# A change to a kernel

A Trainium2 kernel in Tile. Each change is traced through the code before it is run; then its result is given, and at the end why.

## The inputs

From the reference program:

~~~python
D_MODEL = 1024
BATCH = 1
SEQ = 512
DEPTH = 2
GRID_W = 64
CTX_LEN = 256
HEAD_DIM = 64
ROPE_BASE = 10000.0
NORM_EPS = 1e-6
NEG_INF = -1e30
Q_BLOCK = 128
DIFF_HEADS = 4
DIFF_WIDTH = DIFF_HEADS * 2 * HEAD_DIM
NA_HEADS = 8
NA_WIDTH = NA_HEADS * HEAD_DIM
NA_MAX_ROWS = 8
NA_COLS = 16
AB_Q_COLS = DIFF_WIDTH + NA_WIDTH
AB_IN = 3 * DIFF_WIDTH + 3 * NA_WIDTH
AB_OUT = DIFF_WIDTH + NA_WIDTH
GQA_HEADS = 16
GQA_KV_HEADS = 4
GQA_GROUP = GQA_HEADS // GQA_KV_HEADS
SWA_WINDOW = 128
C_Q_COLS = GQA_HEADS * HEAD_DIM
C_KV_COLS = GQA_KV_HEADS * HEAD_DIM
C_IN = C_Q_COLS + 2 * C_KV_COLS
FFN_HIDDEN = (8 * D_MODEL + 3 * 256 - 1) // (3 * 256) * 256
N_EVEN = (DEPTH + 1) // 2
N_ODD = DEPTH // 2
kernel_name = "hybrid_diffattn_natten_swa_prefix_trunk"
_drawn_inputs = setup_inputs
def setup_inputs(seed: int = 0) -> dict:
    key = jax.random.key(seed)
    ks = jax.random.split(key, 19)
    nrm = lambda k, shape, std: jax.random.normal(k, shape, jnp.float32) * std
    D = D_MODEL
    return {
        'x': nrm(ks[0], (BATCH, SEQ, D), 1.0),
        'c': nrm(ks[1], (BATCH, D), 1.0),
        'ctx': nrm(ks[2], (BATCH, CTX_LEN, D), 1.0),
        'c_ctx': nrm(ks[3], (D,), 1.0),
        'ada_w': nrm(ks[4], (DEPTH, D, 6 * D), 0.5 * D ** -0.5),
        'ada_b': nrm(ks[5], (DEPTH, 6 * D), 0.02),
        'norm_g': 1.0 + nrm(ks[6], (DEPTH, 2, D), 0.01),
        'w_in_ab': nrm(ks[7], (N_EVEN, D, AB_IN), D ** -0.5),
        'w_out_ab': nrm(ks[8], (N_EVEN, AB_OUT, D), AB_OUT ** -0.5),
        'diff_lambda': nrm(ks[9], (N_EVEN, 4, HEAD_DIM), 0.1),
        'diff_sub_g': 1.0 + nrm(ks[10], (N_EVEN, 2 * HEAD_DIM), 0.01),
        'na_rpb': nrm(ks[11], (N_EVEN, NA_HEADS, 2 * NA_MAX_ROWS - 1, 2 * NA_COLS - 1), 0.1),
        'w_in_c': nrm(ks[12], (N_ODD, D, C_IN), D ** -0.5),
        'w_out_c': nrm(ks[13], (N_ODD, C_Q_COLS, D), C_Q_COLS ** -0.5),
        'attn_sinks': nrm(ks[14], (N_ODD, GQA_HEADS), 0.5),
        'ffn_w1': nrm(ks[15], (DEPTH, D, FFN_HIDDEN), D ** -0.5),
        'ffn_w3': nrm(ks[16], (DEPTH, D, FFN_HIDDEN), D ** -0.5),
        'ffn_w2': nrm(ks[17], (DEPTH, FFN_HIDDEN, D), FFN_HIDDEN ** -0.5),
        'final_g': 1.0 + nrm(ks[18], (D,), 0.01),
    }
def setup_inputs(seed=0):
    import zlib
    import numpy as np
    out = dict(_drawn_inputs(seed))
    spreads = {}
    factors = {'norm_g': 8.0,
     'diff_lambda': 8.0,
     'diff_sub_g': 21.95,
     'na_rpb': 8.0,
     'attn_sinks': 8.0,
     'final_g': 32.686}
    for name, (base, spread) in spreads.items():
        noise = np.random.default_rng([zlib.crc32(name.encode()), seed]).standard_normal(out[name].shape)
        drawn = base * np.exp(spread * noise) if base else spread * noise
        out[name] = jnp.asarray(drawn.astype(out[name].dtype))
    for name, factor in factors.items():
        out[name] = (out[name] * factor).astype(out[name].dtype)
    return out
~~~

## The kernel

This version passes the check below. Parts that the changes do not touch are left out, as marked.

~~~python
from contextlib import ExitStack, nullcontext
import concourse.bass as bass
import concourse.tile as tile
from concourse import mybir
from concourse._compat import with_exitstack
from concourse.masks import make_identity
F32 = mybir.dt.float32
F32R = mybir.dt.float32r
AF = mybir.ActivationFunctionType
ALU = mybir.AluOpType
AX = mybir.AxisListType
PSUM = bass.MemoryType.PSUM
P = 128
D = 1024
KT = D // P
NX = 512
NC = 256
NT = NX + NC
ROWS = 8
COLS = 64
HID = 2816
HT = HID // P
EPS = 1e-6
# ... lines 24 to 26 left out
def f32(ap):
    return ap.bitcast(F32)
# ... lines 29 to 56 left out
):
    nc = tc.nc
    const = ctx.enter_context(tc.tile_pool(name="const", bufs=1, reuse_waits="tile"))
    wpool = ctx.enter_context(tc.tile_pool(name="wpool", bufs=3, reuse_waits="tile"))
# ... lines 61 to 64 left out
    by_hand = ExitStack()
    by_hand.enter_context(tc.manual_schedule(engines={ENG.PE, ENG.DVE, ENG.Activation, ENG.Pool, ENG.SP}))
# ... lines 67 to 72 left out
    xr = [res_tile() for _ in range(KT)]
# ... lines 74 to 78 left out
    ones = const.tile([P, P], F32, name="ones")
    nc.vector.memset(ones, 1.0)
    epst = const.tile([P, 1], F32, name="epst")
# ... lines 82 to 93 left out
    mod = [const.tile([P, 6, 2, KT], F32, name=f"mod{l}") for l in range(2)]
    amod = [const.tile([P, 2, 2, KT], F32, name=f"amod{l}") for l in range(2)]
# ... lines 96 to 100 left out
        def add(self, src, kind="w", eng=None):
# ... lines 102 to 107 left out
            raw = self.pools["raw"]().tile([P, 1024], F32, tag="raw", name="raw")
            nc.sync.dma_start(raw if len(src.shape) == 2 else raw.rearrange("p (a n) -> p a n", a=src.shape[1]), src)
            return raw
        def request(self, upto):
            while len(self.raws) < min(upto, len(self.items)):
                src, kind, _ = self.items[len(self.raws)]
                if kind == "made":
                    self.raws.append([self.load(z) for z in src])
                    continue
                pool, tag = (self.pools["ada"], "ada") if kind == "ada" and self.pools.get("ada") else (wpool, "raw")
                raw = pool.tile([P, 1024], F32, tag=tag, name="raw")
                nc.sync.dma_start(raw, src)
                self.raws.append(raw)
# ... lines 121 to 144 left out
        def next(self, ahead=2, more=0):
            self.make(self.at + 1 + ahead)
            self.request(len(self.loaded) + more if more else min(self.at + 4, len(self.loaded) + 3))
            self.at += 1
            return self.loaded[self.at - 1]
        def part_tiles(self):
            pool = self.pools["parts"]()
            return [pool.tile([P, 1024], F32R, tag=z, name=z) for z in ("wh", "wl")]
# ... lines 153 to 158 left out
    S = Stream()
    def split(hi, lo, src, scale=1.0):
        nc.scalar.activation(hi, src, AF.Copy, scale=scale)
        return nc.vector.tensor_sub(lo, src, f32(hi))
    def split_by_dma(hi, lo, src):
        nc.scalar.activation(lo, src, AF.Copy, scale=-1.0)
        nc.gpsimd.dma_start(f32(lo), src, accum_op=ALU.add)
        nc.scalar.copy(hi, src)
    def mm3(ps, wh, wl, xh, xl, n=KT):
        for k in range(n):
            nc.tensor.matmul(ps, wh(k), xh(k), start=k == 0, stop=False)
            nc.tensor.matmul(ps, wh(k), xl(k), start=False, stop=False)
            end = nc.tensor.matmul(ps, wl(k), xh(k), start=False, stop=k == n - 1)
        return end
    def keep_busy(ps, n, after=None):
        for _ in range(n):
# ... lines 175 to 179 left out
    before = [None]
    def wo_slices(t, i):
        return [(lambda k, v=z.rearrange("p (i k m) -> p i k m", i=2, m=P)[:, i]: v[:, k, :]) for z in t]
# ... lines 183 to 190 left out
    def ada_out(sb, psum, pieces):
        pt = psum()
# ... lines 193 to 215 left out
        nc.vector.scalar_tensor_tensor(junk, raw, 1.0, cs[0], op0=ALU.mult, op1=ALU.mult, accum_out=col[:, 0])
        nc.vector.scalar_tensor_tensor(junk, raw, 1.0, cs[1], op0=ALU.mult, op1=ALU.mult, accum_out=col[:, 1])
# ... lines 218 to 220 left out
    class PoolMap:
        def __init__(self, **tags):
            self.tags = tags
        def tile(self, shape, dtype, tag, name, **kw):
            pool, t, bufs = self.tags[tag]
            return pool.tile(shape, dtype, tag=t, name=name, bufs=bufs)
    def act_tables(name, after):
        with tc.issue_after(after.ins):
            return nc.scalar.preload_act_table_set(name)
# ... lines 230 to 234 left out
    def rstd_of(ps, accs, dim, pool):
        n = accs[0].shape[-1]
        for i, a in enumerate(accs):
            nc.tensor.matmul(ps[:, 0:n], ones, a, start=i == 0, stop=i == len(accs) - 1)
        return rstd_from(ps, n, dim, pool)
    def rstd_from(ps, n, dim, pool):
        v = pool.tile([P, n], F32, tag="ns_v", name="ns_v")
        y = pool.tile([P, n], F32, tag="ns_y", name="ns_y")
        t = pool.tile([P, n], F32, tag="ns_t", name="ns_t")
        nc.scalar.activation(t, ps[:, 0:n], AF.Ln, bias=epst, scale=1.0 / dim)
        nc.vector.tensor_scalar(v, ps[:, 0:n], 1.0 / dim, EPS, op0=ALU.mult, op1=ALU.add)
        nc.scalar.activation(y, t, AF.Exp, scale=-0.5)
# ... lines 247 to 250 left out
    def sq_sum(xs, pool, apart=False):
        n = xs[0].shape[-1]
        accs = [pool.tile([P, n], F32, tag=f"ns_a{e}", name="ns_a") for e in range(2)]
        for k, xk in enumerate(xs):
            e = int(k in (1, 3, 5))
            if k < 2:
                nc.scalar.activation(accs[e], xk, AF.Square)
                continue
            sq = pool.tile([P, n], F32, tag="ns_s", name="ns_s", bufs=2)
            nc.scalar.activation(sq, xk, AF.Square)
            if apart and k == KT - 1:
                return accs + [sq]
            if e:
                nc.gpsimd.tensor_add(accs[e], accs[e], sq)
            else:
                nc.vector.tensor_add(accs[e], accs[e], sq)
        return accs
    hb = [hpool.tile([P, 2, NT], F32R, name=f"hb{k}") for k in range(KT)]
    hx, hc = [t[:, :, 0:NX] for t in hb], [t[:, :, NX:NT] for t in hb]
    def h_make(k, h, xk, r, l, i, v, pool):
        n = h.shape[-1]
        t = pool.tile([P, n], F32, tag="ns_h", name="ns_h", bufs=2)
        b = mod[l][:, 3 * i, v, k : k + 1]
        nc.vector.scalar_tensor_tensor(t, xk, amod[l][:, i, v, k : k + 1], r, op0=ALU.mult, op1=ALU.mult)
        act = nc.scalar.activation(h[:, 0, :], t, AF.Identity, bias=b, scale=1.0)
        h_made.append((act, nc.vector.scalar_tensor_tensor(h[:, 1, :], t, b, f32(h[:, 0, :]), op0=ALU.add, op1=ALU.subtract)))
        return act
    xh = lambda k: hx[k][:, 0, :]
    xl = lambda k: hx[k][:, 1, :]
    ch = lambda k: hc[k][:, 0, :]
    cl = lambda k: hc[k][:, 1, :]
# ... lines 282 to 295 left out
    def rope_of(ps, pool, t=None):
        if t is None:
            t = pool.tile([P, NX], F32, tag="rt", name="rt", bufs=2)
        u = pool.tile([P, NX], F32, tag="ru", name="ru", bufs=1)
        nc.vector.stream_shuffle(u, ps, mask=SWAP16)
# ... lines 301 to 304 left out
    def unbroken(products):
        last = None
        for f in products:
            with tc.issue_after(last.ins) if last else nullcontext(), tc.high_priority() if last else nullcontext():
                last = f()
# ... lines 310 to 328 left out
    def v_group(ps, g, w):
        for j in range(2):
            tt = 2 * g + j
            for k in range(KT):
                wh, wl = w[k // 4][0](k % 4), w[k // 4][1](k % 4)
# ... lines 334 to 358 left out
    def half(t, i):
        return t[:, 512 * i : 512 * i + 512]
    def pair_weights(l, p, pool):
        state = []
        def fn(raw):
            if raw:
                (a11, a12), (a21, a22) = ([half(z, i) for i in range(2)] for z in raw)
                sums = [pool.tile([P, 1024], F32, tag="sum", name="sum") for _ in range(2)]
                (s1, s3), (s2, s4) = ([half(z, i) for i in range(2)] for z in sums)
                def ready(n):
# ... lines 369 to 385 left out
        hi, lo = S.part_tiles()
# ... lines 387 to 408 left out
    def pair_weights0(p):
        raws, done = [], []
# ... lines 411 to 424 left out
                hi, lo = [small_parts[0].tile([P, 512], F32R, tag=t, name=t) for t in ("wh", "wl")]
# ... lines 426 to 434 left out
        hi, lo = S.part_tiles()
# ... lines 436 to 439 left out
        hi, lo = t[:, 0:1024], t[:, 1024:2048]
# ... lines 441 to 444 left out
        hi, lo = S.part_tiles()
# ... lines 446 to 489 left out
    with ExitStack() as st:
        sps = st.enter_context(tc.tile_pool(name="a_s", bufs=2, space=PSUM, reuse_waits="tile"))
        lin = st.enter_context(tc.tile_pool(name="a_lin", bufs=2, space=PSUM, reuse_waits="tile"))
        tps = st.enter_context(tc.tile_pool(name="a_t", bufs=2, space=PSUM, reuse_waits="tile"))
        linp = lambda: lin.tile([P, NX], F32, tag="lin", name="lin")
        tp = lambda shape=(P, 512): tps.tile(list(shape), F32, tag="t", name="t")
# ... lines 496 to 505 left out
        sp = st.enter_context(tc.tile_pool(name="a_stack", bufs=2, reuse_waits="tile"))
        rp = st.enter_context(tc.tile_pool(name="a_rope", bufs=1, reuse_waits="tile"))
        rbuf = rp.tile([P, 2 * NX], F32, name="rbuf")
        rt = [rbuf[:, 0:NX], rbuf[:, NX : 2 * NX]]
        def qk_tiles(u):
# ... lines 511 to 514 left out
            if u < 4:
                units[u]["k2"] = sp.tile([P, 2, NT], F32R, tag="k2", name="k2", bufs=1)
        def qk_x(u, key, ps):
            col = NC + 64 if key == "q" and u >= 4 else NC
            scale = -0.125 if key == "q" else 1.0
# ... lines 520 to 523 left out
        def qk_c(u, key, w):
            wh, wl = w
# ... lines 526 to 533 left out
        with ExitStack() as s0:
            p0 = s0.enter_context(tc.tile_pool(name="p0", bufs=1, reuse_waits="tile"))
# ... lines 536 to 546 left out
                    t = z.tile([P, 1024], F32, tag="raw" if z is wpool else "ada", name="raw")
# ... lines 548 to 551 left out
                raw = wpool.tile([P, 1024], F32, tag="raw", name="raw")
# ... lines 553 to 585 left out
                sb = p0.tile([P, NX], F32, tag="ns_t", name="ada_acc")[:, 0:256]
# ... lines 587 to 602 left out
                return [pool.tile([P, 1024], F32R, tag=t, name=t) for t in ("wh", "wl")] + [raw]
# ... lines 604 to 676 left out
            t = p0.tile([P, NX], F32, tag="ns_v", name="ns_a")
            accs = [t[:, NC * e : NC * e + NC] for e in range(2)]
            def c_sq(k):
# ... lines 680 to 682 left out
                sq = p0.tile([P, NX], F32, tag="ns_s", name="ns_s", bufs=2)[:, 0:NC]
# ... lines 684 to 725 left out
            nct = lambda tag: p0.tile([P, NX], F32, tag=tag, name=tag, bufs=2 if tag == "ns_s" else 1)[:, 0:NC]
# ... lines 727 to 729 left out
            rus = [rp.tile([P, NX], F32, tag="ru", name="ru", bufs=1), p0.tile([P, NX], F32, tag="ns_s", name="ru", bufs=2)]
# ... lines 731 to 739 left out
                t = p0.tile([P, NC], F32, tag="ns_h", name="ns_h", bufs=2)
# ... lines 741 to 754 left out
            for k in range(KT):
                for ps, w in ((pck, wk), (pcq, wq)):
                    wh, wl = (z.rearrange("p (k m) -> p k m", m=P)[:, k, :] for z in w[0:2])
# ... lines 758 to 773 left out
            lamt = p0.tile([P, 2 * NC], F32, tag="ns_s", name="lamt", bufs=2)[:, 0:NC].rearrange("p (a d) -> p a d", d=64)
            nc.gpsimd.dma_start(lamt, lam4)
            lprod = p0.tile([P, NX], F32, tag="ns_v", name="lprod")[:, 0:P].rearrange("p (a d) -> p a d", d=64)
# ... lines 777 to 800 left out
            def f(g):
                if g == 0:
                    d["w"] = vload()
                    vunits[u] = sp.tile([P, 6, 256], F32, tag="v", name="v")
                ps = linp().rearrange("p (t c) -> p t c", t=2)
                v_group(ps, g, d["w"])
                nc.scalar.copy(vunits[u][:, 2 * g : 2 * g + 2, :], ps)
# ... lines 808 to 810 left out
        def softmax_ctx(u):
            s = sp2((P, 2, 2, 256))
            if u < 4:
                q, k1, k2 = (units[u][z] for z in ("q", "k", "k2"))
# ... lines 815 to 838 left out
            return ap.tile([P, *n, P], F32, tag="pt", name="pt", bufs=1)
        turned = {}
        def diff_steps(u):
            at = ap.tile([P, NT], F32, tag="at", name="at")
            vc = slice((u % 2) * P, (u % 2) * P + P)
            steps = []
            def x_step(i):
                d = {}
                def a():
                    q, k1, k2 = (units[u][z] for z in ("q", "k", "k2"))
# ... lines 849 to 864 left out
                def b():
# ... lines 866 to 868 left out
                    pt = turned["d"]
# ... lines 870 to 891 left out
            def cb():
# ... lines 893 to 897 left out
                pt = pt_tile(4).rearrange("p (a b) c -> p a (b c)", b=2)
# ... lines 899 to 903 left out
                sq = ap.tile([P, NT], F32, tag="p", name="sn_q", bufs=5)
# ... lines 905 to 927 left out
        def na_steps(u):
            at = ap.tile([P, NT], F32, tag="at", name="at")
            hv = [slice(64 * (2 * (u % 2) + c), 64 * (2 * (u % 2) + c) + 64) for c in range(2)]
            steps = []
            def x_step(j):
# ... lines 933 to 938 left out
                def a():
                    qh, kh = heads_of(u)
                    ql = [lambda a, t=t: t[:, a, NC + P * j : NC + P * (j + 1)] for t in qh]
                    bias = nbs[j % 2]
# ... lines 943 to 964 left out
                def b():
# ... lines 966 to 968 left out
                    pt = turned["n"]
# ... lines 970 to 1025 left out
            def f(s_, k):
                if (s_, k) == (2, 0):
                    load_rows([tables, rbuf])
                junk = rp.tile([P, NX], F32, tag="ru", name="junk", bufs=1).bitcast(mybir.dt.bfloat16)
                raw = S.next()
                if s_ < 5:
                    return ada_rows(0, s_, k, [tables, rbuf], raw, junk)
                with tc.issue_after(last_sum[0].ins):
                    ada_rows(0, s_, k, [tables, rbuf], raw, junk)
# ... lines 1035 to 1047 left out
            def f():
                if m < KT - 1:
                    raw = ap.tile([P, NT], F32, tag="p", name="ar", bufs=5)
                    nc.sync.dma_start(raw, aT_dram[m])
                    parts = [(0, COLS, NC)]
                else:
                    raw = att0[m]
                    parts = [(0, COLS - 8, NC + 64), (COLS - 8, COLS, NC)]
                for c0, c1, a in parts:
                    z = [hx[m][:, i, :].rearrange("p (r c) -> p r c", r=ROWS)[:, :, c0:c1] for i in range(2)]
                    src = raw[:, a : a + ROWS * (c1 - c0)].rearrange("p (c r) -> p r c", r=ROWS)
                    nc.scalar.copy(z[0], src)
                    nc.vector.tensor_sub(z[1], src, f32(z[0]))
                split(hc[m][:, 0, :], hc[m][:, 1, :], raw[:, 0:NC])
            return f
        def wo_chunk(m, w, which, k0):
            wh, wl = wo_slices(w, m % 2)
# ... lines 1065 to 1080 left out
            def f():
                w = S.next()
                for m in (2 * t, 2 * t + 1):
                    wo_chunk(m, w, "x", 0)
                    wo_chunk(m, w, "c", 0)
# ... lines 1086 to 1114 left out
        held = []
# ... lines 1116 to 1124 left out
        nmap = PoolMap(
            ns_a0=(ap, "at", 2), ns_a1=(ap, "at", 2), ns_s=(ap, "p", 5), ns_h=(ap, "p", 5),
            ns_v=(ap, "at", 2), ns_y=(ap, "at", 2), ns_t=(ap, "p", 5),
# ... lines 1128 to 1134 left out
        nmap = PoolMap(
            ns_a0=(sp, "k1", 2), ns_a1=(sp, "k1", 2), ns_s=(sp, "v", 2), ns_h=(sp, "q", 2),
            ns_v=(sp, "k1", 2), ns_y=(sp, "k2", 1), ns_t=(sp, "v", 2),
# ... lines 1138 to 1142 left out
    with ExitStack() as st:
        H = NT // 2
        fp = st.enter_context(tc.tile_pool(name="f_work", bufs=1, reuse_waits="tile"))
        small_parts.append(st.enter_context(tc.tile_pool(name="f_parts", bufs=1, reuse_waits="tile")))
# ... lines 1147 to 1163 left out
        class Carve:
            def __init__(self, places):
                sq = [2, 3]
                self.places = places
                self.tags = dict(ns_a0=[0], ns_a1=[1], ns_s=sq, ns_h=sq, ns_v=[4], ns_y=[5], ns_t=[0])
            def tile(self, shape, dtype, tag, name, **kw):
                turn = self.tags[tag]
                turn.append(turn.pop(0))
                return self.places[turn[-1]]
# ... lines 1173 to 1247 left out
        def seven(c, u, first=lambda: None, late=False):
            def product(name, part):
                ps = fps()[:, 0:H]
                wh, wl = (wslice(z) for z in part)
# ... lines 1252 to 1292 left out
        def down(js, count):
            n = 1024 // len(js)
            for it in range(len(js)):
                hi, lo = S.next(S.fitting(3, 3), 1)
                for m0 in range(it * n // P, (it + 1) * n // P, 2):
                    ps = [(fps(), fps()[:, 0:NC]) for _ in range(2)]
                    for a, j in enumerate(js):
                        for i in range(2):
                            w = slice(n * a + (m0 + i) * P - n * it, n * a + (m0 + i + 1) * P - n * it)
# ... lines 1302 to 1307 left out
        def down_last(js):
            w = [S.next(3 - i, 1) for i in range(4)]
            part = lambda i, m: [z[:, m * P : (m + 1) * P] for z in w[i]]
            ps = [fps() for _ in range(KT)]
            for i in range(2):
                for m in range(KT):
                    mm_down(ps[m], *part(i, m), js[i], 0, i == 0, False)
            for m in range(KT):
                for i in (2, 3):
                    mm_down(ps[m], *part(i, m), js[i], 0, False, i == 3)
                to_residual(m, ps[m], 0)
            for m in range(KT):
                ps = fps()[:, 0:NC]
                for i in range(4):
                    mm_down(ps, *part(i, m), js[i], 1, i == 0, i == 3)
# ... lines 1323 to 1326 left out
            sums = [spool0[0][:, NC * i : NC * i + NC] for i in range(2)]
            c_sums.extend(sq_sum(cr, Carve(sums + [q[:, NC * i : NC * i + NC] for i in range(2)])))
        rows(4, h_made[-1][1])
        for n, sg in enumerate(supers0):
            for p in sg:
# ... lines 1332 to 1340 left out
                else:
# ... lines 1342 to 1350 left out
                    z, u = z_tile(), s_tile()
                    mul = lambda i, y: nc.vector.tensor_mul(c[i], y, c[i])
                    end = seven([z[:, 0], z[:, 1], u, z[:, 0]], u, lambda: mul(0, z[:, 0]))
                    mul(3, z[:, 0])
                    mul(1, z[:, 1])
                    mul(2, u)
                    g_made[:] = [nc.scalar.copy(g[:, 0, :], q), nc.vector.tensor_sub(g[:, 1, :], q, f32(g[:, 0, :]))]
                    end = g_made[1]
                    gt[2 * p], gt[2 * p + 1] = g[:, :, 0:NT], g[:, :, NT : 2 * NT]
                    rows(1 if p < 9 else 0, end)
# ... lines 1361 to 1366 stand in the diff
        tps = st.enter_context(tc.tile_pool(name="g_t", bufs=3, space=PSUM, reuse_waits="tile"))
        npool = st.enter_context(tc.tile_pool(name="g_norm", bufs=1, reuse_waits="tile"))
        kp = st.enter_context(tc.tile_pool(name="g_kv", bufs=1, reuse_waits="tile"))
        gp = st.enter_context(tc.tile_pool(name="g_work", bufs=2, reuse_waits="tile"))
        linp = lambda: lin.tile([P, NX], F32, tag="lin", name="lin")
        tp = lambda shape=(P, 512): tps.tile(list(shape), F32, tag="t", name="t")
        XC = NC + 2
        gm = kp.tile([P, 2, 642], F32, name="gm")
        gm0 = kp.tile([P, 2, 514], F32, name="gm0")
        k1 = kp.tile([P, 2, 2, NT + 2], F32R, name="gk1")
        k2 = kp.tile([P, 2, 2, NT + 2], F32R, name="gk2")
# ... lines 1378 to 1387 left out
        def q_tile(m):
            qs[m] = gp.tile([P, 2, NX], F32R, tag="gq", name="gq", bufs=4)
            return qs[m]
        def k_x(i, w):
            ps = tp()
            mm3(ps, *w, xh, xl)
            evac_whole(k1[:, i], XC, NX, rope_of(ps, gp), 1.0)
        def k_c(i, w):
            ps = tp()
            mm3(ps[:, 0:NC], *w, ch, cl)
            evac_whole(k1[:, i], 2, NC, ps[:, 0:NC], 1.0)
            swap_halves(k2[:, i], k1[:, i])
        def v_part(g, w):
            ps = tp((P, 2, 256))
            v_group(ps, g, w)
            nc.scalar.copy(v[:, 2 * g : 2 * g + 2, :], ps)
        cmap = PoolMap(ns_v=(gp, "p", 5), ns_y=(gp, "p", 5), ns_t=(gp, "p", 5), ns_h=(gp, "p", 5))
        qs = {}
        w0 = [wslice(t) for t in S.next()]
        k_x(0, w0)
        r = rstd_of(linp(), c_sums, D, cmap)
        for k in range(KT):
            h_make(k, hc[k], cr[k], r, 1, 0, 1, cmap)
        wv = [tuple(wslice(t, 256) for t in S.next(1 - i)) for i in range(2)]
# ... lines 1412 to 1414 left out
        ps = tp()
        mm3(ps, *[wslice(t) for t in S.next()], xh, xl)
        evac_whole(q_tile(0), 0, NX, rope_of(ps, gp), -0.125)
        w1_ = [wslice(t) for t in S.next()]
# ... lines 1419 to 1422 left out
        def att(m):
            if m < 4:
                return hc[2 * m], hc[2 * m + 1]
            return [hx[m][:, i, :].rearrange("p (a n) -> p a n", a=2) for i in range(2)]
# ... lines 1427 to 1430 left out
        jobs, filler, turned = [], [], [None]
        now = [0]
        s_of, p_of, rs_of, mx_of = {}, {}, {}, {}
        x1 = {}
# ... lines 1435 to 1440 left out
        def score_products(n):
# ... lines 1442 to 1444 left out
            keys = (k2, k1) if j else (k1, k2)
            s_of[n] = [sps.tile([P, 1024], F32, tag="s", name="s") for _ in range(2)]
            for o, k in ((512 - XC, slice(0, XC)), (512, slice(XC + lo * P, XC + hi * P + P))):
                for z, (a, b) in enumerate(((0, 0), (0, 1), (1, 0))):
                    for c in range(2):
                        r = slice(64 * c, 64 * c + 64)
                        nc.tensor.matmul(
                            s_of[n][c][:, o : o + k.stop - k.start], qs[m][r, a, i * P : (i + 1) * P],
                            keys[c][r, side, b, k], start=z == 0, stop=z == 2,
                        )
        def masked(n):
            m, i = divmod(n, 4)
            rs_of[n], mx_of[n] = (gp.tile([P, 2], F32, tag=z, name=z, bufs=4) for z in ("rs", "mx"))
            for c in range(2):
                sv = s_of[n][c][:, 512 - XC : 512 - XC + width(n)]
                nc.vector.tensor_tensor_reduce(
                    out=sv, in0=sv, in1=(gm0 if i == 0 else gm)[:, c, 0 : width(n)], op0=ALU.add, op1=ALU.min,
                    scale=1.0, scalar=snk[:, 2 * m + c : 2 * m + c + 1], accum_out=mx_of[n][:, c : c + 1],
                )
        def powers(n, c):
            p = gp.tile([P, 642], F32, tag="p", name="p", bufs=5)
            nc.scalar.activation(
                p[:, 0 : width(n)], s_of[n][c][:, 512 - XC : 512 - XC + width(n)], AF.Exp,
                bias=mx_of[n][:, c : c + 1], scale=-1.0, accum_out=rs_of[n][:, c : c + 1],
            )
            p_of[n, c] = p
        def divided(n):
            nc.vector.reciprocal(rs_of[n], rs_of[n])
            for c in range(2):
                z = p_of[n, c][:, 2 : width(n)]
                nc.gpsimd.tensor_scalar(z, z, rs_of[n][:, c : c + 1], 1.0, op0=ALU.mult, op1=ALU.mult)
        def turn_products(n):
            if n % 2 == 0:
                turned[0] = gp.tile([P, 2, 10, P], F32, tag="pt", name="pt", bufs=1)
            ts = [tp((P, 4, P)) for _ in range(2)]
# ... lines 1480 to 1482 left out
            if width(n) > XC + 2 * P:
                ts.append(tp((P, 4, P)))
# ... lines 1485 to 1487 left out
        def turn_copy(n, ts, c, copy):
            pt, h = turned[0], n % 2
            if c == 2:
                if len(ts) == 3:
                    copy(pt[:, :, 5 * h + 4, :], ts[2][:, 0:2, :])
            elif n % 4 == 0:
                copy(
                    pt[:, c, 0:6, :].rearrange("p (a b) n -> p a b n", b=3)[:, :, 0:2, :],
                    ts[c].rearrange("p (a b) n -> p a b n", b=2),
                )
            else:
                copy(pt[:, c, 5 * h : 5 * h + 4, :], ts[c])
        def value_products(n):
            m, i = divmod(n, 4)
            i, kv, pt, o, both = i + 1, m // 2, turned[0], tp(), slice(0, 2 * P)
            def term(k, z, cols):
                return (lambda c: v[:, k, 64 * kv : 64 * kv + 64], lambda c: pt[:, c, z, :], cols)
            values(o, [
                term(0, slice(0, 6, 5), both),
                *([term(i, 2, slice(0, P))] if i > 1 else []),
                term(1 + i, slice(3, 8, 4), both),
                term(2 + i, slice(4, 9, 4), both),
                *([term(3 + i, 9, slice(P, 2 * P))] if i < 3 else []),
# ... lines 1511 to 1525 stand in the diff
            t = gp.tile([P, NX], F32, tag="rt", name="rt", bufs=2)
            nc.scalar.copy(t, ps)
            def rope():
                u = gp.tile([P, NX], F32, tag="ru", name="ru", bufs=1)
                nc.vector.stream_shuffle(u, t, mask=SWAP16)
                nc.vector.tensor_mul(t, t, cost)
                nc.gpsimd.tensor_mul(u, u, sint)
                nc.gpsimd.tensor_add(t, t, u)
                q = q_tile(m)
                jobs.append((
                    1, now[0] + 2, 0.75, lambda: nc.scalar.activation(q[:, 0, :], t, AF.Copy, scale=-0.125),
                    lambda: nc.vector.scalar_tensor_tensor(q[:, 1, :], t, -0.125, f32(q[:, 0, :]), op0=ALU.mult, op1=ALU.subtract),
                ))
            jobs.append((0, now[0] + 1, 1.43, lambda: None, rope))
            to_make()
        def q_products(m):
            d = {}
            def f(z):
                k, part = divmod(z, 3)
                if z == 0:
                    d["w"], d["ps"] = [wslice(t) for t in S.next(0)], linp()
                wh, wl = d["w"]
                nc.tensor.matmul(d["ps"], (wl if part == 2 else wh)(k), (xl if part == 1 else xh)(k), start=z == 0, stop=z == 23)
                if z == 23:
                    q_end(m, d["ps"])
            return [lambda z=z: f(z) for z in range(24)]
        def residual(m, cs, ps):
# ... lines 1553 to 1604 stand in the diff
                    jobs.remove(job)
                    picked.append(job)
                    job[3]()
            if 0 < n <= last:
                divided(n - 1)
            if n < last:
                score_products(n)
                masked(n)
            if not odd and 4 <= n <= last:
                dst, o = value_products(n - 4)
# ... lines 1615 to 1622 stand in the diff
            if n < last:
                powers(n, 0)
            if not odd and 4 <= n <= last:
                nc.scalar.copy(dst[0], o)
                nc.vector.tensor_sub(dst[1], o, f32(dst[0]))
            if n < last:
                powers(n, 1)
            if ts:
                if odd:
                    turn_copy(n - 2, ts, 1, scalar_copy if n < last else vector_copy)
                else:
                    turn_copy(n - 2, ts, 0, scalar_copy)
                    turn_copy(n - 2, ts, 1, vector_copy)
                turn_copy(n - 2, ts, 2, scalar_copy)
# ... lines 1637 to 1692 stand in the diff
        fp = st.enter_context(tc.tile_pool(name="h_work", bufs=1, reuse_waits="tile"))
        npool = PoolMap(
            ns_a0=(fp, "s", 2), ns_a1=(fp, "s", 2), ns_s=(fp, "q", 2), ns_h=(fp, "q", 2),
            ns_v=(fp, "s", 2), ns_y=(fp, "s", 2), ns_t=(fp, "s4", 1),
        )
        wmore = st.enter_context(tc.tile_pool(name="h_parts", bufs=3, reuse_waits="tile"))
        rmore = st.enter_context(tc.tile_pool(name="h_raw", bufs=1, reuse_waits="tile"))
        spool.append(st.enter_context(tc.tile_pool(name="h_sums", bufs=2, reuse_waits="tile")))
        S.pools["parts"] = Turns(wmore, wmore, wmore, wpool, wpool, wpool)
        S.pools["raw"] = Turns(rmore, wpool, wpool, wpool)
# ... lines 1703 to 1706 left out
        sums = {}
        def token_sums():
            full = []
            for k in range(0, KT // 2, 2):
                t = f32(g_tile()).rearrange("p a (b n) -> p a b n", b=2)
                for b in range(2):
                    for i in range(2):
                        h = hx[k + b + 4 * i]
                        nc.vector.tensor_add(t[:, b, i, :], f32(h[:, 0, :]), f32(h[:, 1, :]))
                    full.append(t[:, b])
            for k, t in enumerate(full):
                b11, b12, b21, b22 = (t[:, i, c] for i in range(2) for c in halves)
                z = spool[0].tile([P, 1024], F32, tag="sum", name="sum")
                z = [half(z, i) for i in range(2)]
                t1, t2, t3, t4 = (z[i][:, c] for i in range(2) for c in halves)
                nc.vector.tensor_sub(t1, b11, b12)
                nc.vector.scalar_tensor_tensor(t2, t1, -1.0, b22, op0=ALU.mult, op1=ALU.subtract)
# ... lines 1724 to 1726 left out
                for i, (na, nb) in enumerate((("t1", "t2"), ("t3", "t4"))):
                    if i:
                        both = fp.tile([P, 2, 2, H], F32R, tag=f"ts{k}", name="ts")
                        split(both[:, :, 0, :], both[:, :, 1, :], z[i].rearrange("p (a n) -> p a n", a=2))
                        sums[na, k], sums[nb, k] = both[:, 0], both[:, 1]
                    else:
                        for q, nm in enumerate((na, nb)):
                            sums[nm, k] = hc[4 * q + k]
                            split(sums[nm, k][:, 0, :], sums[nm, k][:, 1, :], z[i][:, halves[q]])
                sums["b11", k] = hx[k][:, :, halves[0]]
                sums["b21", k] = hx[k + 4][:, :, halves[0]]
                sums["b22", k] = hx[k + 4][:, :, halves[1]]
        gt = {}
        def plain_pair(p):
            g = g_tile()
            for j in (2 * p, 2 * p + 1):
                ps = [fps() for _ in range(2)]
                if j:
                    w = []
                    for i in range(2):
                        w.append([wslice(z) for z in S.next()])
# ... lines 1748 to 1759 stand in the diff
                gt[j] = g[:, :, NX * (j % 2) : NX * (j % 2) + NX]
                split(gt[j][:, 0, :], gt[j][:, 1, :], s)
        def seven():
            def product(name, part, ps=None):
                ps = fps()[:, 0:H] if ps is None else ps
                wh, wl = (wslice(z) for z in part)
                for k in range(4):
                    b = sums[name, k]
                    nc.tensor.matmul(ps, wh(k), b[:, 0, :], start=k == 0, stop=False)
                    nc.tensor.matmul(ps, wh(k), b[:, 1, :], start=False, stop=False)
                    nc.tensor.matmul(ps, wl(k), b[:, 0, :], start=False, stop=k == 3)
                return ps
            def two(*names, ps=(None, None)):
                t = S.next(4, 3)
                return [product(nm, [half(z, i) for z in t], ps[i]) for i, nm in enumerate(names)]
# ... lines 1775 to 1778 left out
            nc.scalar.copy(s, p1)
# ... lines 1780 to 1782 left out
            g2, _ = two("t2", "b22", ps=(None, r3))
            nc.vector.tensor_add(c[0], g2, s)
            nc.vector.tensor_add(c[1], g1, c[0])
            nc.vector.scalar_tensor_tensor(
                q[:, 2 * H : 4 * H].rearrange("p (a n) -> p a n", a=2), g3.unsqueeze(1).to_broadcast([P, 2, H]), -1.0,
                q[:, 0 : 2 * H].rearrange("p (a n) -> p a n", a=2), op0=ALU.mult, op1=ALU.subtract,
# ... lines 1789 to 1804 left out
        def to_residual(m, ps, c):
            return nc.vector.scalar_tensor_tensor(x1[m][:, c], ps, mod[1][:, 5, 0, m : m + 1], x1[m][:, c], op0=ALU.mult, op1=ALU.add)
        def down(js):
            for i in range(2):
                ps = [fps() for _ in range(4)]
                for n, j in enumerate(js):
                    if n % 2 == 0:
                        hi, lo = S.next(4, 3)
                    for m in range(4):
                        c = slice(512 * (n % 2) + P * m, 512 * (n % 2) + P * m + P)
# ... lines 1815 to 1818 left out
                for m in range(4):
                    to_residual(4 * i + m, ps[m], slice(0, NX))
        fo, gains = [], []
        def norm_tiles(i):
            a = (spool[0], "sum", 2) if i else (fp, "s", 2)
            return PoolMap(ns_a0=a, ns_a1=a, ns_s=(fp, "q", 2), ns_v=(fp, "s", 2), ns_y=a, ns_t=(fp, "s4", 1))
        def final_norm(i):
            c = halves[i]
            pool = norm_tiles(i)
            sq = sq_sum([x1[k][:, c] for k in range(KT)], pool, apart=i == 1)
# ... lines 1829 to 1866 left out
def _layout(i):
# ... lines 1868 to 1903 left out
    key = [np.concatenate([np.arange(128), np.arange(384, 512)])] + [np.arange(128 * j, 256 + 128 * j) for j in range(3)]
    nb = np.full((4, 4, P, 2, 256), NEG, f)
    for j in range(4):
        cq, rq = tok[j] // ROWS, tok[j] % ROWS
        ck, rk = key[j] // ROWS, key[j] % ROWS
        cs = np.clip(cq - 8, 0, COLS - 16)
# ... lines 1910 to 1956 left out
~~~

## The check

Each version is built for the chip and then run in the instruction-level simulator with its race detector on. The run must end, and the outputs must be finite and agree with the reference within bounds. A version can fail by a data race, a semaphore race, a deadlock, NaN or inf, wrong values, a read of memory that it has not written, or a refusal by the build. The simulator fills memory that was never written with NaN and refuses most reads of bytes that still belong to an earlier tile. Tile gives a tile its slot at its first write; tiles of one tag take their slots in the order in which the code first writes them, while other ready work may be reordered; a deadlock over slots is found when the kernel is built.

## Change 1, to the kernel above

~~~diff
--- before.py
+++ after.py
@@ -1361,6 +1361,7 @@
         while ada_raw:
             rows(1, end)
         down_last(hidden(supers0[-1]))
+    by_hand = ExitStack()
     with ExitStack() as st:
         sps = st.enter_context(tc.tile_pool(name="g_s", bufs=2, space=PSUM, reuse_waits="tile"))
         lin = st.enter_context(tc.tile_pool(name="g_lin", bufs=1, space=PSUM, reuse_waits="tile"))
@@ -1511,15 +1512,15 @@
                 term(1, slice(1, 7, 5), both),
             ])
             return [z[:, i // 2, :] for z in att(m)], o[:, both]
-        def to_make():
+        def to_make(place=None, ready=0):
             n = len(S.loaded)
             S.request(n + 3)
             raw = S.raws[n][:, :]
-            hi, lo = (wpool.tile([P, 1024], F32R, tag=z, name=z) for z in ("wh", "wl"))
+            hi, lo = place or (wpool.tile([P, 1024], F32R, tag=z, name=z) for z in ("wh", "wl"))
             S.loaded.append((hi, lo))
             for i in range(2):
                 jobs.append((
-                    2, now[0] + 1, 0.8, lambda i=i: nc.scalar.copy(half(hi, i), half(raw, i)),
+                    2, max(now[0] + 1, ready), 0.8, lambda i=i: nc.scalar.copy(half(hi, i), half(raw, i)),
                     lambda i=i: nc.vector.tensor_sub(half(lo, i), half(raw, i), f32(half(hi, i))),
                 ))
         def q_end(m, ps):
@@ -1553,52 +1554,70 @@
             gate = mod[1][:, 2, 0, m : m + 1]
             nc.vector.scalar_tensor_tensor(x1[m][:, cs], ps, gate, x1[m][:, cs], op0=ALU.mult, op1=ALU.add)
         wos = {}
-        def wo_products(m, second, cs, ps=None):
+        def wo_products(m):
             d = {}
             def f(z):
                 k, part = divmod(z, 3)
-                key = second, m // 2
                 if z == 0:
-                    if key not in wos:
-                        wos[key] = S.next(0)
-                    x1.setdefault(m, xr[m])
-                    d["ps"] = ps() if ps else linp()
-                wh, wl = wo_slices(wos[key], m % 2)
-                if second:
-                    rhs, o = hx[4 + k][:, int(part == 1), cs], d["ps"][:, 0 : cs.stop - cs.start]
-                else:
-                    rhs, o = att(k)[int(part == 1)], d["ps"].rearrange("p (a n) -> p a n", a=2)
-                nc.tensor.matmul(o, (wl if part == 2 else wh)(k), rhs, start=z == 0, stop=z == 11)
+                    if m % 2 == 0:
+                        wos[m // 2] = S.next(0)
+                    x1[m], d["ps"] = xr[m], linp()
+                wh, wl = wo_slices(wos[m // 2], m % 2)
+                o = d["ps"].rearrange("p (a n) -> p a n", a=2)
+                nc.tensor.matmul(o, (wl if part == 2 else wh)(k), att(k)[int(part == 1)], start=z == 0, stop=z == 11)
                 if z == 11:
-                    residual(m, cs, d["ps"][:, 0 : cs.stop - cs.start])
-                    if not second and m % 2:
+                    residual(m, slice(0, NX), d["ps"])
+                    if m == 5:
+                        to_make()
+                        to_make([gp.tile([P, 2, NX], F32R, tag="gq", name="gq", bufs=4).rearrange("p a n -> p (a n)") for _ in range(2)])
+                    elif m == 7:
+                        keys = k2.rearrange("p a b n -> p (a b n)")
+                        to_make([keys[:, 0:1024], keys[:, 1024:2048]], last)
+                        to_make()
+                    elif m % 2:
                         to_make()
             return [lambda z=z: f(z) for z in range(12)]
+        halves = [slice(0, 256), slice(256, 512)]
+        second = {}
+        def second_product(m, k, cs=slice(0, NX)):
+            if m % 2 == 0 and m // 2 + 4 not in wos:
+                wos[4 + m // 2] = S.next(0)
+            wh, wl = wo_slices(wos[4 + m // 2], m % 2)
+            for part in range(3):
+                nc.tensor.matmul(
+                    second[m][:, cs], (wl if part == 2 else wh)(k), hx[4 + k][:, int(part == 1), cs],
+                    start=k == part == 0, stop=k == 3 and part == 2 and (m > 4 or cs.start > 0),
+                )
+        def early(m, k):
+            if k == 0:
+                if m in (1, 3):
+                    z = sps.tile([P, 1024], F32, tag="s", name="s")
+                    second[m], second[m + 1] = half(z, 0), half(z, 1)
+                elif m == 0:
+                    second[m] = linp()
+            second_product(m, k)
         def fill(n):
             for _ in range(n):
                 filler.pop(0)()
         for m in range(1, 8):
             filler += q_products(m)
-        whole = slice(0, NX)
         for m in range(8):
-            filler += wo_products(m, 0, whole)
-        o0 = wo_products(0, 1, whole)
-        filler += o0[:9]
+            filler += wo_products(m)
+        filler += [lambda m=m, k=k: early(m, k) for m in range(5) for k in range(3)]
         counts = [
             (0, 24), (0, 14), (0, 10), (0, 11), (0, 2), (0, 11), (0, 5), (0, 14), (0, 5),
             (0, 11), (0, 2), (0, 11), (0, 5), (0, 14), (0, 5), (0, 11), (0, 2), (0, 11),
             (0, 4), (8, 5), (0, 4), (3, 10), (0, 2), (0, 12), (0, 4), (8, 5), (0, 4), (3, 10), (0, 2), (0, 12),
-            (0, 4), (0, 5), (0, 0), (0, 0),
+            (0, 1), (0, 2), (0, 4), (0, 4),
         ]
         scalar_copy, vector_copy = nc.scalar.copy, nc.vector.tensor_copy
         last = 4 * 8
-        by_hand = ExitStack()
         by_hand.enter_context(tc.manual_schedule(engines={ENG.PE, ENG.DVE, ENG.Activation, ENG.Pool}))
         to_make()
         for n in range(last + 2):
             now[0] = n
             odd = n % 2
-            room, picked = 2.6 if odd else 0.9, []
+            room, picked = 9 if n > last - 2 else 2.6 if odd else 0.9, []
             for job in sorted(jobs, key=lambda z: z[:2]):
                 if job[1] <= n and job[2] <= room:
                     room -= job[2]
@@ -1615,8 +1634,6 @@
             ts = None
             if n >= 2:
                 fill(counts[n][0])
-                if n == last + 1:
-                    pass
                 ts = turn_products(n - 2)
                 if odd:
                     turn_copy(n - 2, ts, 0, scalar_copy)
@@ -1637,56 +1654,114 @@
             fill(counts[n][1])
             for job in picked:
                 job[4]()
-            if n == last:
-                big = [sps.tile([P, 1024], F32, tag="s", name="s") for _ in range(2)]
-                place = [lambda z=z: half(big[z // 2], z % 2) for z in range(4)]
-                outs = [o0] + [wo_products(m, 1, whole if m < 2 else slice(0, 256), place[m - 1]) for m in range(1, 5)]
-                for f in outs[1][:9]:
-                    f()
             if n % 4 == 0 and 0 < n + 4 < last:
                 sink(n // 4 + 1, gm0)
             if n % 4 == 0 and 0 < n < last:
                 sink(n // 4, gm)
-        for m in (2, 3):
-            for f in outs[m][:9]:
-                f()
         dst, o = value_products(last - 2)
         nc.scalar.copy(dst[0], o)
         nc.vector.tensor_sub(dst[1], o, f32(dst[0]))
-        for f in outs[4][:9]:
-            f()
+        fill(4)
+        assert not jobs and not filler
+        turned = gp.tile([P, 2, 10, P], F32, tag="pt", name="pt", bufs=1).rearrange("p a b n -> p (a b n)")
+        sq = [turned[:, 256 * i : 256 * i + 256] for i in range(KT)]
+        room = [gp.tile([P, NX], F32, tag="rt", name="rt", bufs=2) for _ in range(2)] + [gp.tile([P, NX], F32, tag="ru", name="ru", bufs=1)]
+        room = [z[:, c] for z in room for c in halves]
+        scaled = [gp.tile([P, 642], F32, tag="p", name="p", bufs=5) for _ in range(4)]
+        scaled = [z[:, c] for z in scaled for c in halves]
+        h_of = [hc, [z[:, :, halves[1]] for z in hx]]
+        def square(m, c):
+            nc.scalar.activation(sq[m], x1[m][:, halves[c]], AF.Square)
+            if m in (1, 3):
+                nc.gpsimd.tensor_add(sq[m], sq[m - 1], sq[m])
+        def paired():
+            nc.vector.tensor_add(sq[5], sq[4], sq[5])
+        def sum_products(ps, ms):
+            for m in ms:
+                nc.tensor.matmul(ps, ones, sq[m], start=m == 1, stop=m == 7)
+        def root(ps, c):
+            v_, y, t = room[3 * c : 3 * c + 3]
+            nc.scalar.activation(t, ps, AF.Ln, bias=epst, scale=1.0 / D)
+            nc.vector.tensor_scalar(v_, ps, 1.0 / D, EPS, op0=ALU.mult, op1=ALU.add)
+            nc.scalar.activation(y, t, AF.Exp, scale=-0.5)
+            nc.scalar.activation(t, y, AF.Square)
+            nc.vector.scalar_tensor_tensor(t, t, -0.5, v_, op0=ALU.mult, op1=ALU.mult)
+            nc.vector.scalar_tensor_tensor(y, t, 1.5, y, op0=ALU.add, op1=ALU.mult)
+            return y
+        def h_hi(k, c, r):
+            nc.vector.scalar_tensor_tensor(scaled[k], x1[k][:, halves[c]], amod[1][:, 1, 0, k : k + 1], r, op0=ALU.mult, op1=ALU.mult)
+            nc.scalar.activation(h_of[c][k][:, 0, :], scaled[k], AF.Identity, bias=mod[1][:, 3, 0, k : k + 1], scale=1.0)
+        def h_lo(k, c):
+            h = h_of[c][k]
+            nc.vector.scalar_tensor_tensor(
+                h[:, 1, :], scaled[k], mod[1][:, 3, 0, k : k + 1], f32(h[:, 0, :]), op0=ALU.add, op1=ALU.subtract,
+            )
+        def second_sum(m):
+            residual(m, halves[1], second[m][:, halves[1]])
+            square(m, 1)
+        def more_weights(by_dma):
+            S.request(len(S.loaded) + 3)
+            raw = S.raws[len(S.loaded)]
+            hi, lo = (wpool.tile([P, 1024], F32R, tag=z, name=z) for z in ("wh", "wl"))
+            S.loaded.append((hi, lo))
+            if by_dma:
+                return split_by_dma(hi, lo, raw)
+            nc.scalar.copy(hi, raw)
+            return lambda: nc.vector.tensor_sub(lo, raw, f32(hi))
         for m in range(5):
-            for f in outs[m][9:]:
-                f()
-        by_hand.close()
-        assert not jobs and not filler
-        def wo1(m, w, c0, n):
-            wh, wl = wo_slices(w, m % 2)
-            ps = tp()
-            cs = slice(c0, c0 + n)
-            mm3(ps[:, 0:n], wh, wl, lambda k: hx[4 + k][:, 0, cs], lambda k: hx[4 + k][:, 1, cs], 4)
-            residual(m, cs, ps[:, 0:n])
-        wos[1, 3] = S.next(0)
-        for m in (5, 6, 7):
-            wo1(m, wos[1, m // 2], 0, 256)
-        held = [(m, wos[1, m // 2]) for m in range(2, KT)]
-        halves = [slice(0, 256), slice(256, 512)]
-        sums = sq_sum([x1[k][:, halves[0]] for k in range(KT)], npool)
-        for m, w in held[:1]:
-            wo1(m, w, 256, 256)
-        r = rstd_of(tp(), sums, D, cmap)
+            second_product(m, 3, halves[0])
+        for m in range(5, KT):
+            second[m] = tp()
+            for k in range(4):
+                second_product(m, k, halves[0])
+        for m in range(KT):
+            residual(m, halves[0], second[m][:, halves[0]])
+            square(m, 0)
+            if m == 5:
+                paired()
+        ps = sps.tile([P, 1024], F32, tag="s", name="s")
+        ps = [half(ps, c)[:, 0:256] for c in range(2)]
+        sum_products(ps[0], (1, 3, 5, 6, 7))
+        for m in range(5):
+            second_product(m, 3, halves[1])
+        for m in range(5):
+            second_sum(m)
+        more_weights(True)
+        r = root(ps[0], 0)
+        for m in range(5, KT):
+            for k in range(4):
+                second_product(m, k, halves[1])
+        h_hi(0, 0, r)
+        h_hi(1, 0, r)
+        h_lo(0, 0)
+        h_hi(2, 0, r)
+        h_lo(1, 0)
+        second_sum(5)
+        paired()
+        h_hi(3, 0, r)
+        h_lo(2, 0)
+        second_sum(6)
+        h_hi(4, 0, r)
+        h_lo(3, 0)
+        second_sum(7)
+        sum_products(ps[1], (1, 3, 5, 6, 7))
+        h_hi(5, 0, r)
+        h_lo(4, 0)
+        h_hi(6, 0, r)
+        h_lo(5, 0)
+        h_hi(7, 0, r)
+        h_lo(6, 0)
+        lo = more_weights(False)
+        h_lo(7, 0)
+        r2 = root(ps[1], 1)
+        h_hi(0, 1, r2)
+        h_hi(1, 1, r2)
         for k in range(KT):
-            h_make(k, hc[k], x1[k][:, halves[0]], r, 1, 1, 0, cmap)
-        for m, w in held[1:]:
-            wo1(m, w, 256, 256)
-        nmap = PoolMap(
-            ns_a0=(npool, "ns_a0", 1), ns_a1=(npool, "ns_a1", 1), ns_s=(npool, "ns_s", 2), ns_h=(gp, "gq", 4),
-            ns_v=(gp, "p", 5), ns_y=(gp, "p", 5), ns_t=(gp, "p", 5),
-        )
-        r = rstd_of(tp(), sq_sum([x1[k][:, halves[1]] for k in range(KT)], nmap), D, nmap)
-        for k in range(KT):
-            act = h_make(k, hx[k][:, :, halves[1]], x1[k][:, halves[1]], r, 1, 1, 0, nmap)
-        act_tables("silu_and_others", act)
+            h_lo(k, 1)
+            if k + 2 < KT:
+                h_hi(k + 2, 1, r2)
+        lo()
+        nc.scalar.preload_act_table_set("silu_and_others")
         for k in range(KT):
             nc.sync.dma_start(f32(hx[k][:, :, halves[0]]), f32(hc[k]))
     with ExitStack() as st:
@@ -1748,12 +1823,14 @@
                         mm3(ps[i], *w[i], xh, xl)
                 else:
                     w = [[wslice(z) for z in S.next(1 - i)] for i in range(2)]
-                    for c in range(2):
-                        for i in range(2):
-                            if c:
-                                mm3(ps[i][:, halves[1]], *w[i], lambda k: hx[k][:, 0, halves[1]], lambda k: hx[k][:, 1, halves[1]])
-                            else:
-                                mm3(ps[i][:, halves[0]], *w[i], ch, cl)
+                    for c, h in ((0, hc), (1, [z[:, :, halves[1]] for z in hx])):
+                        for k in range(KT):
+                            for i, (wh, wl) in enumerate(w):
+                                o = ps[i][:, halves[c]]
+                                nc.tensor.matmul(o, wh(k), h[k][:, 0, :], start=k == 0, stop=False)
+                                nc.tensor.matmul(o, wh(k), h[k][:, 1, :], start=False, stop=False)
+                                nc.tensor.matmul(o, wl(k), h[k][:, 0, :], start=False, stop=k == KT - 1)
+                    by_hand.close()
                 s = fp.tile([P, NX], F32, tag="s4", name="silu", bufs=1)
                 nc.scalar.activation(s, ps[0], AF.Silu)
                 nc.vector.tensor_mul(s, ps[1], s)
~~~

### Trace

1. Inventory, in the diff's order.
- A fresh `by_hand = ExitStack()` stands before the g_ pools. It is entered before the first `to_make()` and closed only in `plain_pair`.
- `to_make` gains `place` and `ready`, and touches wpool tags wh/wl, gq tiles and k2.
- `wo_products` is cut to first-half weights only.
- `second_product` and `early` are new. They touch PSUM tags lin, s and t.
- `counts` has a new last row, and the job room is 9 for n > 30.
- The tail is rewritten. It uses pt as squares, rt/ru as `room`, p as `scaled`, one more PSUM tile of tag s, and weights through `more_weights`.
- `plain_pair` reorders its first products by k.

2. Does the filler total match the counts?
- q_products give 7·24 = 168, wo_products 8·12 = 96, early 5·3 = 15: 279 in all.
- The first row of counts sums to 96, the second to 72, the third to 96 and the last to 11, which is 275. The later `fill(4)` makes 279.
- `assert not jobs and not filler` therefore holds for filler.
- The first 264 are exactly q and wo. Then n=30 runs early(0,0), and n=31 runs (0,1) and (0,2). n=32 runs (1,0), (1,1), (1,2), (2,0), and n=33 runs (2,1), (2,2), (3,0), (3,1). `fill(4)` runs (3,2), (4,0), (4,1), (4,2).

3. Do the early products read finished attention?
- They read `hx[4 + k]` for k = 0..2.
- `value_products(n - 4)` at n=30 writes the last part of hx[6], from jobs 26 and 27. early(0,2) comes at n=31.
- hx[7] is read only with k=3, after `value_products(last - 2)`.
- The q products, which read all of hx, end with cumulative count 168 at n=17. The first write to hx[4] is at n=20. No stale read appears.

4. Are the new homes for weights large enough and free?
- `keys` has 2·2·770 = 3080 columns, and 2048 are used.
- `ready` = 32, and the last `score_products` is at n=31, so the last read of k2 is written earlier in the code.
- The two extra gq tiles are the ninth and tenth of four slots, taking those of q4 and q5. wo 5 ends at cumulative 240, inside n=27, while q5 is last read at n=23. This closes.

5. PSUM flags.
- `start=k == part == 0` is true only for k=0, part=0.
- For m ≤ 4 one start over all 512 columns is followed by k=1 and 2. Then k=3 runs on halves[0] and later on halves[1], both accumulating on set bits.
- Halves[0] is read before the stop. The Trainium skill's PSUM page says a synchronised read in the middle of a group is allowed.
- For m ≥ 5 the second start clears the bank's bits but not its data, and halves[0] has its own complete group. `residual(m, halves[0], ...)` is written before it.

6. PSUM slots at the tail: who holds what?
- Pool g_s has bufs=2 with [P, 1024] F32, 4096 bytes or two banks per tile, so four banks. lin holds one and g_t three. That is all eight.
- early(1,0) at n=32 takes one s tile, call it Z1: `second[m], second[m + 1] = half(z, 0), half(z, 1)` for m=1 and 2. early(3,0) takes Z2 for m=3 and 4.
- Before them, s_of[31] took both slots, and `powers(31, 1)` is its last reader at n=31. Z1 and Z2 therefore get slots.
- second[0] is the lin tile. `second[m] = tp()` for m=5, 6, 7 takes the three t slots, after the `o` of `value_products(last - 2)` has been read. These too are obtainable.

7. What does the next s tile wait for?
- `ps = sps.tile([P, 1024], F32, tag="s", name="s")` is the third live tile of a two-slot tag. Its first write is in `sum_products(ps[0], (1, 3, 5, 6, 7))`, the matmul with m=1.
- Its slot is that of Z1, or at best Z2. Question: is either finished by then?
- After `sum_products` the code writes `for m in range(5): second_product(m, 3, halves[1])`. For m=1 and 2 this writes `second[m][:, cs]` in Z1, for m=3 and 4 in Z2.
- Then `second_sum(m)` reads `second[m][:, halves[1]]` from the same tiles.
- So the release of Z1 needs residual(2, halves[1]). That needs the PE product for m=2, which stands after `sum_products` on PE.

8. Could the scheduler move those products ahead?
- `by_hand.enter_context(tc.manual_schedule(engines={ENG.PE, ENG.DVE, ENG.Activation, ENG.Pool}))` covers PE, and `by_hand.close()` is reached only in `plain_pair`. PE order is the code's order here.
- The sum matmul waits for the slot, the slot for the DVE residual, the residual for a PE matmul behind the sum matmul. The cycle has no escape: Z2 has the same shape, and taking `half(ps, c)[:, 0:256]` does not shrink the tile below a slot.
- In the removed code the norm sum used `tp()`, with the second products held differently, so that code's slot order says nothing in favour of this one.

9. Remaining places.
- sq uses eight 256-column pieces of pt, 2048 of 2560.
- `scaled` has four p tiles giving eight halves of 256, inside 642. The pool tag has 5.
- `room` has six pieces, three per norm.
- Sum order: sq[0] folds into sq[1], sq[2] into sq[3] and sq[4] into sq[5], so the products over 1, 3, 5, 6, 7 cover all eight.
- `gpsimd.tensor_add` works on SBUF only, which is legal.
- The `plain_pair` loop accumulates two groups in separate banks per i. The start for c=1 comes after c=0 is complete.
- No other fault shows in the printed lines. How S orders its left-out loads cannot be checked.

10. Weighing. The slot cycle of steps 7 and 8 is fixed by PE order and holds on every schedule. It involves no values, so it is met when the slots are assigned at build, before any simulation. The forecast is a deadlock over the s slots, found by the build.

Verdict before the run: it deadlocks (chance of passing: 4 in 100).

### Result

The version deadlocked.

~~~text
DeadlockException: Deadlock detected!
Tile raw_12081 (needed by I-12082, InstDMACopy from kernel.py::119) is waiting for a slot of tag 'raw' (without tag= or offset=, a tile's tag is its name) of pool 'wpool' (bufs=3); all of that tag's slots are held by raw_11668, raw_11670, raw_11997.
Tile s_11964 (needed by I-11965, InstMatmult from kernel.py::1681) is waiting for a slot of tag 's' (without tag= or offset=, a tile's tag is its name) of pool 'g_s' (bufs=2); all of that tag's slots are held by s_11818, s_11851.
If the tiles on a line above must be live at the same time, raise bufs= for their tag or give some of them another tag.
  line 2029, in kernel: with tile.TileContext(nc, schedule_with_timeline_sim=True) as tc:
~~~

## Trying a fix

Step 7 found it: `s_11964` is the norm-sum tile, held off by Z1 and Z2, `s_11818` and `s_11851`; the waiting `raw_12081` follows from it. The sums need columns with no unfinished product: `second[7]` and `second[5]`, first halves, whose groups end and are read earlier.

~~~diff
--- before.py
+++ after.py
@@ -1720,6 +1720,5 @@
             if m == 5:
                 paired()
-        ps = sps.tile([P, 1024], F32, tag="s", name="s")
-        ps = [half(ps, c)[:, 0:256] for c in range(2)]
+        ps = [second[m][:, halves[0]] for m in (7, 5)]
         sum_products(ps[0], (1, 3, 5, 6, 7))
         for m in range(5):
~~~

No third s tile is asked for, so PE reaches the remaining products, and the blocked weight loads follow. The new risk is sharing banks: each sum's start clears bits only where both half groups are finished or not begun, and the second product for m=7 must wait for `root` to read its bank, which is written earlier. A later fault hidden by the deadlock, in left-out lines or the hand-ordered h_ section, remains possible but less likely. Chance of passing: 83 in 100.

The patched version stopped with an error in the simulator.

~~~text
RuntimeError: Attempt to read from psum tensor lin_11729 but that data is in the middle of an accumulation group. 
~~~

### A second try, on top of the first

The slot deadlock is gone; the build passes and a fault it hid shows. `lin_11729` is `second[0]`, the only tile of `linp()` with an unfinished group at the tail. Its group starts over 512 columns at k=0. The k=3 products on `halves[0]` carry no stop, since `(m > 4 or cs.start > 0)` is false for m=0, and `residual(0, halves[0], ...)` then reads the bank. Step 5 accepted that read because the chip allows it; the simulator refuses it. The tiles of m=1 to 4 have the same slip. One repair is to end each group before its first read. Taking k=3 over the whole width for m below 5, with its stop, does so; a stop on `halves[0]` alone would leave later products adding to a group already ended.

~~~diff
--- before.py
+++ after.py
@@ -1587,5 +1587,5 @@
                 nc.tensor.matmul(
                     second[m][:, cs], (wl if part == 2 else wh)(k), hx[4 + k][:, int(part == 1), cs],
-                    start=k == part == 0, stop=k == 3 and part == 2 and (m > 4 or cs.start > 0),
+                    start=k == part == 0, stop=k == 3 and part == 2,
                 )
         def early(m, k):
@@ -1710,5 +1710,5 @@
             return lambda: nc.vector.tensor_sub(lo, raw, f32(hi))
         for m in range(5):
-            second_product(m, 3, halves[0])
+            second_product(m, 3)
         for m in range(5, KT):
             second[m] = tp()
@@ -1722,6 +1722,4 @@
         ps = [second[m][:, halves[0]] for m in (7, 5)]
         sum_products(ps[0], (1, 3, 5, 6, 7))
-        for m in range(5):
-            second_product(m, 3, halves[1])
         for m in range(5):
             second_sum(m)
~~~

For m below 5 the group now has one start at k=0 and one stop at k=3, both over 512 columns, before either half is read. Each product is still formed once. For m from 5 on, each half is its own group, and the sums in `second[7]` and `second[5]` start and stop between them. What remains is a fault further on, such as a race or wrong values in code the simulator had not reached. Chance of passing: 82 in 100.

The patched version passed the check.

The run confirms that the patched version builds, ends and agrees with the reference; it was not run on a chip. The first patch removes the slot cycle; the second meets a rule of the simulator. For m below 5 it gives up holding the second half's k=3 products behind the first norm sum, and Tile's bank order makes m=7's second half wait for `root` to read its bank. The first half of `second[6]` could hold a sum as well.

One sentence of the second try needs correcting. Only the sum in `second[7]` stands between its two half groups; the sum in `second[5]` starts after both of its half groups are ended and read. That a stop added on `halves[0]` would leave later products adding to an ended group was not run; on hardware, the Trainium skill's PSUM page says, marking the last matmul of a group has no observable effect.

## Why change 1 failed

A tile gets a slot only when every use of the tile it replaces can finish; with PE in code order, no such use may stand on PE behind the new tile's first write, or wait for a product that does. The rule comes from Tile's slots and the manual schedule. Before the change `tp()` held the norm sum.

The second rule comes from the simulator: for matmuls issued as here, a PSUM group must have its stop before its data is read. The removed code stopped each group before `residual`. On the chip a synchronised read inside a group is allowed, so there only the simulator objects.

On a chip. The build stops while the instructions are being ordered, so no program exists and nothing reaches a chip.

The trace in hindsight. The forecast was right. Steps 7 and 8 decided it and hold. The recount agrees: 96 + 72 + 96 + 11 + 4 = 279 filler items, 240 items are reached inside n=27, and 3080 columns exist in `keys`. The trace did not predict the `raw` line, which went with the deadlock in the next run. Step 5 is true of the chip but did not ask what the simulator does: the first try's run refused the read of `halves[0]` before the stop, so step 9's "No other fault shows in the printed lines" was false. The patched version passed with the stop put before that read, and its values agree. Step 9 left the order of loads in `S` open for want of lines; the pass shows no fault there but not the left-out lines themselves.

To carry over. When tiles are held across a new use of their tag on a hand-ordered engine, count the live tiles against `bufs` at the new tile's first write, and check that no access of a tile it must replace stands behind that write on the engine or waits for something that does. Check also that each PSUM group has its stop before its first read, since the simulator refuses a read that the chip would allow.
